# A change to a kernel

A Trainium2 kernel in raw Bass. Each change is traced through the code before it is run; then its result is given, and at the end why.

## The inputs

From the reference program:

~~~python
D_MODEL = 1024
BATCH = 1
SEQ = 512
DEPTH = 1
CHUNK = 64
Q_BLOCK = 128
EPS = 1e-6
D_MIX = D_MODEL
SB_WIDTH = D_MIX // 2
SB_HEADS = 8
SB_HEAD_DIM = SB_WIDTH // SB_HEADS
GLA_WIDTH = D_MIX - SB_WIDTH
GLA_HEADS = 4
GLA_DV = GLA_WIDTH // GLA_HEADS
GLA_DK = GLA_DV // 2
GLA_KEY_WIDTH = GLA_HEADS * GLA_DK
GLA_GATE_RANK = 16
GLA_GATE_TAU = 16.0
IN_SIZES = (SB_WIDTH, SB_WIDTH, SB_WIDTH,
            GLA_KEY_WIDTH, GLA_KEY_WIDTH, GLA_WIDTH,
            GLA_GATE_RANK,
            GLA_WIDTH)
D_IN_PROJ = SB_WIDTH * 3 + GLA_KEY_WIDTH * 2 + GLA_WIDTH + GLA_GATE_RANK + GLA_WIDTH
PEER_HEADS = 8
PEER_N_KEYS = 128
PEER_N_EXPERTS = PEER_N_KEYS * PEER_N_KEYS
PEER_QUERY_DIM = 256
PEER_HALF = PEER_QUERY_DIM // 2
PEER_TOPK = 16
PEER_TOKEN_BLOCK = 128
kernel_name = "hybrid_sb_gla_peer_adaln_block"
_drawn_inputs = setup_inputs
def setup_inputs(seed: int = 0) -> dict:
    key = jax.random.key(seed)
    ks = jax.random.split(key, 16)
    d = D_MODEL
    nrm = jax.random.normal
    return {
        "x": nrm(ks[0], (BATCH, SEQ, d), jnp.float32),
        "c": nrm(ks[1], (BATCH, d), jnp.float32),
        "w_ada": nrm(ks[2], (DEPTH, d, 6 * d), jnp.float32) * (0.5 * d ** -0.5),
        "b_ada": nrm(ks[3], (DEPTH, 6 * d), jnp.float32) * 0.05,
        "w_in": nrm(ks[4], (DEPTH, d, D_IN_PROJ), jnp.float32) * d ** -0.5,
        "w_gla_gate_up": nrm(ks[5], (DEPTH, GLA_GATE_RANK, GLA_KEY_WIDTH), jnp.float32) * GLA_GATE_RANK ** -0.5,
        "b_gla_gate": nrm(ks[6], (DEPTH, GLA_KEY_WIDTH), jnp.float32) * 0.1,
        "g_sb_norm": 1.0 + 0.02 * nrm(ks[7], (DEPTH, SB_WIDTH), jnp.float32),
        "g_gla_norm": 1.0 + 0.02 * nrm(ks[8], (DEPTH, GLA_WIDTH), jnp.float32),
        "w_out": nrm(ks[9], (DEPTH, D_MIX, d), jnp.float32) * D_MIX ** -0.5,
        "w_peer_q": nrm(ks[10], (DEPTH, d, PEER_HEADS * PEER_QUERY_DIM), jnp.float32) * d ** -0.5,
        "peer_keys_a": nrm(ks[11], (DEPTH, PEER_HEADS, PEER_N_KEYS, PEER_HALF), jnp.float32) * PEER_HALF ** -0.5,
        "peer_keys_b": nrm(ks[12], (DEPTH, PEER_HEADS, PEER_N_KEYS, PEER_HALF), jnp.float32) * PEER_HALF ** -0.5,
        "peer_u": nrm(ks[13], (DEPTH, PEER_N_EXPERTS, d), jnp.float32) * d ** -0.5,
        "peer_v": nrm(ks[14], (DEPTH, PEER_N_EXPERTS, d), jnp.float32) * PEER_HEADS ** -0.5,
        "g_final": 1.0 + 0.02 * nrm(ks[15], (d,), jnp.float32),
    }
def setup_inputs(seed=0):
    import zlib
    import numpy as np
    out = dict(_drawn_inputs(seed))
    spreads = {}
    factors = {'b_gla_gate': 6.65,
     'g_sb_norm': 125.22,
     'g_gla_norm': 196.848,
     'g_final': 23.561,
     'w_peer_q': 8.0,
     'peer_keys_a': 8.0,
     'peer_keys_b': 8.0,
     'peer_u': 8.0,
     'peer_v': 8.0}
    for name, (base, spread) in spreads.items():
        noise = np.random.default_rng([zlib.crc32(name.encode()), seed]).standard_normal(out[name].shape)
        drawn = base * np.exp(spread * noise) if base else spread * noise
        out[name] = __import__('jax').numpy.asarray(drawn.astype(out[name].dtype))
    for name, factor in factors.items():
        out[name] = (out[name] * factor).astype(out[name].dtype)
    return out
~~~

## The kernel

This version passes the check below. Parts that the changes do not touch are left out, as marked.

~~~python
from contextlib import ExitStack
import concourse.bass as bass
from concourse import mybir
from concourse.bass import ds
F32 = mybir.dt.float32
F32R = mybir.dt.float32r
BF16 = mybir.dt.bfloat16
U32 = mybir.dt.uint32
I32 = mybir.dt.int32
ALU = mybir.AluOpType
ACT = mybir.ActivationFunctionType
AX = mybir.AxisListType
P = 128
D, T = 1024, 512
KD = D // P
TB = T // P
EPS = 1e-6
SB_HEADS, SB_DH = 8, 64
GLA_HEADS, GLA_DK, GLA_DV, GLA_CHUNK, GLA_RANK, GLA_TAU = 4, 64, 128, 64, 16, 16.0
GLA_PAIRS = GLA_HEADS // 2
N_CHUNKS = T // GLA_CHUNK
PEER_HEADS, N_KEYS, TOPK = 8, 128, 16
SBQ, SBK, GLQ, GLK, GLR, N_PROJ = 0, 4, 8, 10, 12, 16
FRONT_PROJ = GLR
NEG = -3.0e38
MASKED = -1.0e30
CONSTS = 11
FILLS = 4
PAIR_ROWS = [(a, TOPK // (a + 1)) for a in range(TOPK)]
PAIR_START = [sum(n for _, n in PAIR_ROWS[:a]) for a in range(TOPK)]
N_PAIRS = sum(n for _, n in PAIR_ROWS)
PLACE_BITS = 14
N_EXPERTS = N_KEYS * N_KEYS
assert N_EXPERTS == 1 << PLACE_BITS and N_PAIRS << PLACE_BITS < 1 << 24
NEAR = TOPK // 2
NEAR_PAIRS = sum(NEAR // (a + 1) for a in range(NEAR))
PAIR_PARTS = [*((a, 1, 0, NEAR // (a + 1)) for a in range(4)), (4, 4, 0, 1),
              *((a, 1, NEAR // (a + 1), TOPK // (a + 1) - NEAR // (a + 1)) for a in range(5)), (5, 3, 1, 1), (8, 8, 0, 1)]
PICKS = PEER_HEADS * TOPK
G_TOK = 32
G_CELLS = N_EXPERTS * G_TOK
ROW_TOK = P
DENSE = T - ROW_TOK
DENSE_TILES = DENSE // P
G_TILES = DENSE // G_TOK
LOOSE_TILES = 2
LOOSE = LOOSE_TILES * P
SPREADS = LOOSE_TILES * TOPK
TURN_START = [0, 6, 16, 26, 36, 46, 56, 66, 80]
# ... lines 50 to 55 stand in the diff
            return n0 + max(0, b - b0) * (n1 - n0) // (b1 - b0)
    return PICKS
ROW_BLOCK = [next(b for b in range(2 * N_KEYS) if rows_by(b + 1) > q) for q in range(PICKS)]
def turns(eng, n, body):
    body(0)
    with eng.Fori(1, n) as i:
        body(i)
def wait_count(eng, sem, count):
    if not isinstance(count, int) or count > 0:
        eng.wait_ge(sem, count)
def keep_warm(pe, ones, bank, count):
    for n in range(count):
        pe.matmul(bank[:, 0:P], ones[:], ones[:], start=True, stop=True)
class Projections:
    PAIR = 2
    def __init__(self, nc, ctx, io):
        sb = lambda n, d: ctx.enter_context(nc.sbuf_tensor(n, [P, KD, P], d))
        sem = lambda n: ctx.enter_context(nc.semaphore(n))
        slots = range(self.PAIR)
        self.io = io
        self.raw = [sb(f"w_proj{n}", F32) for n in slots]
        self.hi = [sb(f"w_proj_hi{n}", F32R) for n in slots]
        self.lo = [sb(f"w_proj_lo{n}", F32R) for n in slots]
        self.w_in = [sem(f"w_proj_in{n}") for n in slots]
        self.hi_done, self.lo_done, self.prod, self.kept = sem("w_hi_done"), sem("w_lo_done"), sem("proj_done"), sem("proj_kept")
    def load(self, sp, c):
        n = c % self.PAIR
        if c >= self.PAIR:
            sp.wait_ge(self.lo_done, c - self.PAIR + 1)
        sp.dma_start(self.raw[n][:], self.io["w_proj"][c]).then_inc(self.w_in[n], 16)
    def high(self, act, c):
        n = c % self.PAIR
        act.wait_ge(self.w_in[n], 16 * (c // self.PAIR + 1))
        if c >= self.PAIR:
            act.wait_ge(self.prod, c - self.PAIR + 1)
            act.wait_ge(self.lo_done, c - self.PAIR + 1)
        act.copy(self.hi[n][:], self.raw[n][:]).then_inc(self.hi_done, 1)
    def low(self, eng, c):
        n = c % self.PAIR
        eng.wait_ge(self.hi_done, c + 1)
        if c >= self.PAIR:
            eng.wait_ge(self.prod, c - self.PAIR + 1)
        eng.tensor_tensor(self.lo[n][:], self.raw[n][:], self.hi[n][:].bitcast(F32), ALU.subtract).then_inc(self.lo_done, 1)
    def products(self, pe, c, out, h_hi, h_lo, rows):
        n = c % self.PAIR
        for k in rows:
            pe.matmul(out, self.hi[n][:, k], h_hi[:, k], start=(k == 0), stop=False)
            pe.matmul(out, self.hi[n][:, k], h_lo[:, k], start=False, stop=False)
            last = pe.matmul(out, self.lo[n][:, k], h_hi[:, k], start=False, stop=(k == KD - 1))
        if KD - 1 in rows:
            last.then_inc(self.prod, 1)
def front_stage(nc, io, keep, t16, v8, gx, proj):
    with ExitStack() as ctx:
        sb = lambda n, s, d=F32: ctx.enter_context(nc.sbuf_tensor(n, s, d))
        pb = lambda n, s: ctx.enter_context(nc.psum_tensor(n, s, F32))
        spent = keep["spent"]
        def sem(n):
            spent.append(ctx.enter_context(nc.semaphore(n)))
            return spent[-1]
        xT, mod, h_hi, h_lo = keep["xT"], keep["mod"], keep["h_hi"], keep["h_lo"]
        TURNS, PAIR = FRONT_PROJ // 2, proj.PAIR
        N_ADA, HALF = 3 * KD, KD // 2
        PER_TURN = [3, 2, 3, 2, 3]
        first_of = [KD + sum(PER_TURN[:j]) for j in range(TURNS)]
        BY_TURN = [range(first_of[j], first_of[j + 1]) for j in range(TURNS - 1)]
        BY_VALUE = dict(zip((KD, KD + 2, KD + 4), range(first_of[TURNS - 1], N_ADA)))
        column = lambda u, part: u + part * KD if u < KD else 2 * u + part
        c_row = sb("c_row", [P, D])
        dots = sb("mod_dots", [P, 6 * KD])
        b_cols = sb("b_cols", [P, 6 * KD])
        AR, VR, XQ = 4, 4, 4
        w_ada = [sb(f"w_ada{n}", [P, 2, D]) for n in range(AR)]
        sq = sb("sq_x", [P, 4, T])
        rstd = sb("rstd_x", [P, T])
        scaled = sq
# ... lines 131 to 294 left out
        def _(dve):
# ... lines 296 to 332 left out
            for k in range(KD):
# ... lines 334 to 347 left out
                elif k + 1 < KD:
# ... lines 349 to 437 left out
class LinearOperands:
    SCALAR_STEPS, VECTOR_STEPS = 8, 8 + 4 * GLA_PAIRS
    def __init__(self, nc, ctx, t16, gx):
        sb = lambda n, s: ctx.enter_context(nc.sbuf_tensor(n, s, F32, side="right"))
        sem = lambda n: ctx.enter_context(nc.semaphore(n))
# ... lines 443 to 455 left out
    def scalar_step(self, act, n):
        if n == 0:
            act.activation(self.mag[:], self.x[:], ACT.Abs).then_inc(self.log, 1)
        elif n == 1:
            act.wait_ge(self.log, 1)
            act.activation(self.mag[:], self.mag[:], ACT.Exp, scale=-1.0).then_inc(self.log, 1)
        elif n == 2:
            act.wait_ge(self.log, 2)
            act.activation(self.mag[:], self.mag[:], ACT.Ln, bias=1.0).then_inc(self.log, 1)
        elif n == 3:
            act.wait_ge(self.chain, 8)
            act.activation(self.q_in[:], self.k_mid[:], ACT.Exp, scale=1.0 / GLA_TAU).then_inc(self.exps, 1)
        elif n == 4:
            act.wait_ge(self.exps, 1)
            act.activation(self.k_mid[:], self.k_mid[:], ACT.Exp, scale=-1.0 / GLA_TAU).then_inc(self.exps, 1)
        elif n == 5:
            last_row = self.bc[:].rearrange("p a (c t) -> p a c t", c=N_CHUNKS)[:, :, :, GLA_CHUNK - 1]
            act.activation(self.carry[:], last_row, ACT.Exp, scale=1.0 / GLA_TAU).then_inc(self.exps, 1)
        elif n == 6:
            act.activation(self.k_dec[:], self.k_dec[:], ACT.Exp, scale=1.0 / GLA_TAU).then_inc(self.exps, 1)
        elif n == 7:
            act.wait_ge(self.exps, 3)
            act.activation(self.q_st[:], self.bc[:], ACT.Exp, scale=1.0 / GLA_TAU).then_inc(self.exps, 1)
    def vector_step(self, dve, n):
# ... lines 480 to 484 left out
        elif n == 1:
            dve.wait_ge(self.chain, 1)
            dve.tensor_tensor(self.x[:], self.x[:], self.mag[:], ALU.subtract).then_inc(self.chain, 1)
        elif n < 4:
# ... lines 489 to 492 left out
        elif n < 8:
# ... lines 494 to 502 left out
        else:
# ... lines 504 to 508 left out
            elif kind < 3:
# ... lines 510 to 513 left out
def stick_breaking(nc, io, keep, t16, v8, catT, operands, proj, blank, g_dram):
    with ExitStack() as ctx:
        sb = lambda n, s, d=F32: ctx.enter_context(nc.sbuf_tensor(n, s, d))
        pb = lambda n, s: ctx.enter_context(nc.psum_tensor(n, s, F32))
        sem = lambda n: ctx.enter_context(nc.semaphore(n))
        ND, IN_FLIGHT, LAG = SB_HEADS // 2 * TB, TB, 2
# ... lines 520 to 551 left out
        def _(pe):
            def scores(d):
                p, s = place(d)
                if d >= IN_FLIGHT:
                    pe.wait_ge(w_done, d - IN_FLIGHT + 1)
# ... lines 557 to 667 left out
def gated_linear(nc, io, keep, t16, v8, catT, operands):
    with ExitStack() as ctx:
        sb = lambda n, s, d=F32: ctx.enter_context(nc.sbuf_tensor(n, s, d))
        pb = lambda n, s: ctx.enter_context(nc.psum_tensor(n, s, F32))
        sem = lambda n: ctx.enter_context(nc.semaphore(n))
# ... lines 673 to 744 left out
        def _(pe):
# ... lines 746 to 779 left out
            for c in range(NC):
# ... lines 781 to 788 left out
                if c >= 1:
                    pe.wait_ge(st_done, GLA_PAIRS * c)
                    for h in range(GLA_HEADS):
# ... lines 792 to 796 left out
                        elif h >= GLA_HEADS - 2:
                            last.then_inc(inter, 1)
def mixer_back(nc, io, keep, t16, v8, gx, catT, query, up):
    with ExitStack() as ctx:
        sb = lambda n, s, d=F32: ctx.enter_context(nc.sbuf_tensor(n, s, d))
        pb = lambda n, s: ctx.enter_context(nc.psum_tensor(n, s, F32))
        sem = lambda n: ctx.enter_context(nc.semaphore(n))
# ... lines 804 to 979 left out
class UpProducts:
    RING, LEAD, AHEAD, DEEP, FIRST = 4, 2, 3, 6, 2
    def __init__(self, nc, ctx, io, keep):
        sem = lambda n: ctx.enter_context(nc.semaphore(n))
# ... lines 984 to 1051 left out
class PickedRows:
    RING = 4
    def __init__(self, nc, ctx, io):
        sb = lambda n, s, d=F32: ctx.enter_context(nc.sbuf_tensor(n, s, d))
        sem = lambda n: ctx.enter_context(nc.semaphore(n))
# ... lines 1057 to 1064 left out
    def gather(self, pool, q):
# ... lines 1066 to 1069 left out
        pool.indirect_dma_start(out=self.row[n][:].rearrange("p a d -> p (a d)"), out_offset=None, in_=self.table,
                                in_offset=bass.IndirectOffsetOnAxis(ap=self.index[:, q:q + 1], axis=0)).then_inc(self.row_in[n], 16)
# ... lines 1072 to 1098 left out
class Picks:
    def __init__(self, nc, ctx, life, rows):
        sb = lambda n, s, d=F32: ctx.enter_context(nc.sbuf_tensor(n, s, d))
        sem = lambda n: life.enter_context(nc.semaphore(n))
        self.rows = rows
        self.expert, self.gate = sb("expert", [P, DENSE_TILES, PICKS]), sb("gate", [P, TB, PICKS])
        self.cell, self.owed = sb("gate_cell", [P, LOOSE_TILES, PICKS], U32), sb("gate_owed", [P, LOOSE_TILES, PICKS])
# ... lines 1106 to 1143 left out
    def owe(self, dve, g):
        return dve.tensor_tensor(self.owed[:, :, self.own(g)], self.gate[:, 1:1 + LOOSE_TILES, self.own(g)], self.twins[:], ALU.add)
def retrieval(nc, life, io, keep, picks, up, rows, h_row, query, g_dram, spread):
    with ExitStack() as ctx:
        sb = lambda n, s, d=F32: ctx.enter_context(nc.sbuf_tensor(n, s, d))
        pb = lambda n, s: ctx.enter_context(nc.psum_tensor(n, s, F32))
        sem = lambda n: life.enter_context(nc.semaphore(n))
        h_hi, h_lo, ident = keep["h_hi"], keep["h_lo"], keep["ident"]
        expert, gate = picks.expert, picks.gate
# ... lines 1153 to 1161 left out
        rest = sb("rest", [P, 2, TB, N_KEYS])
        top = sb("top_keys", [P, 2, TB, TOPK])
        idx = sb("top_idx", [P, 2, TB, TOPK], U32)
        num = sb("top_num", [P, 2, TB, TOPK])
        cand = sb("cand", [P, TB, N_PAIRS])
        cnum = sb("cand_num", [P, TB, N_PAIRS], I32)
        crest = sb("cand_rest", [P, TB, N_PAIRS])
        ctop = sb("cand_top", [P, TB, TOPK])
        cpos = sb("cand_pos", [P, TB, TOPK], U32)
        cplace = sb("cand_place", [P, TB, TOPK], I32)
        board = sb("match_board", [P, LOOSE_TILES * TOPK * (PICKS - 2 * TOPK)])
        near, far = TB * NEAR * NEAR_PAIRS, TB * (TOPK - NEAR) * N_PAIRS
        hits = [board[:, 0:near].bitcast(I32).rearrange("p (b k n) -> p b k n", b=TB, k=NEAR),
                board[:, near:near + far].bitcast(I32).rearrange("p (b k n) -> p b k n", b=TB, k=TOPK - NEAR)]
        ex = picks.ex
        picked = sb("picked", [P, TB, TOPK])
        ps_q = query["ps"]
        ps_s = [pb(f"ps_s{s}", [P, T]) for s in range(2)]
        ps_h = [pb(f"ps_h{s}", [P, T]) for s in range(2)]
        iota_done, ident_done, h_turned, h_kept = sem("iota50_done"), sem("ident_r_done"), sem("h_turned"), sem("h_row_kept")
        w_in = [sem(f"wq_in{s}") for s in range(2)]
        wq_hi, wq_lo, q_done = query["hi"], query["lo"], query["done"]
        q_kept, s_done, s_copied, s_read = sem("q_kept"), sem("s_done"), sem("s_copied"), sem("s_read")
        chain, e_in, e_done = sem("topk_chain"), sem("exp_in"), picks.e_done
        LAST = PEER_HEADS - 1
        Q_AT, S_AT = 1, 3
        IOTAS = TOPK + 1 + P // G_TOK * (1 + LOOSE_TILES) + 1
        def ticks(h):
            return [(t, TURN_START[h] + t) for t in range(TURN_START[h + 1] - TURN_START[h])]
        def sync(sp):
            def load_keys(h):
                for s in range(2):
                    sp.wait_ge(s_done, h)
                    sp.dma_start(keys[s][:], io[("keys_a", "keys_b")[s]][h]).then_inc(k_in[s], 16)
            def load_query(h):
                for s in range(2):
                    if h > 1:
                        sp.wait_ge(wq_lo, (h - 1) * 2 + s + 1)
                    sp.dma_start(w[s][:], io["w_q"][h * 2 + s]).then_inc(w_in[s], 16)
            load_query(1)
            for b in range(up.FIRST, up.DEEP):
                up.load(sp, b)
            for h in range(PEER_HEADS):
                for t, b in ticks(h):
                    if t == 0 and h < LAST:
                        load_keys(h + 1)
                    if t == 1 and h + 2 <= LAST:
                        load_query(h + 2)
                    up.sync_at(sp, b)
        def gpsimd(pool):
            for a in range(TOPK):
                pool.memset(place[:, 0, 0, a:a + 1], float(PAIR_START[a] * N_EXPERTS)).then_inc(iota_done, 1)
            pool.iota(place[:, 1, 0], pattern=[[N_EXPERTS, TOPK]], base=0, channel_multiplier=0,
                      allow_small_or_imprecise_dtypes=True).then_inc(iota_done, 1)
            for a in range(P // G_TOK):
                part = slice(a * G_TOK, (a + 1) * G_TOK)
                pool.wait_ge(iota_done, TOPK + 1 + a * (1 + LOOSE_TILES))
                pool.iota(picks.offset[part], pattern=[[0, LOOSE_TILES]], base=0, channel_multiplier=1,
                          allow_small_or_imprecise_dtypes=True).then_inc(iota_done, 1)
                for b in range(LOOSE_TILES):
                    pool.wait_ge(iota_done, TOPK + 2 + a * (1 + LOOSE_TILES) + b)
                    pool.memset(picks.token[part, b:b + 1], float((b * (P // G_TOK) + a) * G_CELLS)).then_inc(iota_done, 1)
            pool.wait_ge(iota_done, IOTAS - 1)
            pool.tensor_tensor(picks.token[:], picks.token[:], picks.offset[:], ALU.add).then_inc(iota_done, 1)
            q = 0
            for g in range(PEER_HEADS):
                for n in range(SPREADS):
                    at = SPREAD_AT + SPREAD_PACE * g + (SPREAD_PACE - SPREAD_REST) * n / SPREADS
                    while q < PICKS and gather_at(q) < at + (SPREAD_REST if n == 0 else 0):
                        rows.gather(pool, q)
                        q += 1
                    pool.wait_ge(up.mul, int(at) - 1)
                    spread_gate(pool, g, n)
            while q < PICKS:
                rows.gather(pool, q)
                q += 1
        def gather_at(q):
            return 7 if q < rows.RING else ROW_BLOCK[q - rows.RING + 1] + 1
        def spread_gate(pool, g, n):
            b, j = n // TOPK, g * TOPK + n % TOPK
            if n == 0:
# ... lines 1243 to 1248 stand in the diff
            def query_of(h, s):
                pe.wait_ge(wq_lo, h * 2 + s + 1)
                pe.wait_ge(q_kept, h * 2)
                for k in range(KD):
                    pe.matmul(ps_q[s][:], w_hi[s][:, k], h_hi[:, k], start=(k == 0), stop=False)
                    pe.matmul(ps_q[s][:], w_hi[s][:, k], h_lo[:, k], start=False, stop=False)
                    last = pe.matmul(ps_q[s][:], w_lo[s][:, k], h_hi[:, k], start=False, stop=(k == KD - 1))
                last.then_inc(q_done, 1)
            def scores_of(h):
                if h > 0:
                    pe.wait_ge(s_copied, h * 2)
                pe.wait_ge(q_kept, h * 2 + 2)
                for s in range(2):
                    pe.wait_ge(k_in[s], h * 16 + 16)
                    for b in range(TB):
                        last = pe.matmul(ps_s[s][:, b * P:(b + 1) * P], q[s][:, b * P:(b + 1) * P], keys[s][:], start=True, stop=True)
                last.then_inc(s_done, 1)
            scores_of(0)
            pe.wait_ge(ident_done, 1)
            for c in range(2):
                for k in range(4):
                    out = ps_h[c][:, k * P:(k + 1) * P]
                    pe.matmul(out, h_hi[:, 4 * c + k, 0:ROW_TOK], ident_r[:], start=True, stop=False)
                    last = pe.matmul(out, h_lo[:, 4 * c + k, 0:ROW_TOK], ident_r[:], start=False, stop=True)
                last.then_inc(h_turned, 1)
            for h in range(PEER_HEADS):
                for t, b in ticks(h):
                    up.product(pe, b)
                    if h < LAST and Q_AT <= t < Q_AT + 2:
                        query_of(h + 1, t - Q_AT)
                    if h < LAST and t == S_AT:
                        scores_of(h + 1)
        def scalar(act):
            def soft(h):
                act.wait_ge(e_in, h + 1)
                act.activation(ex[:], ex[:], ACT.Exp).then_inc(e_done, 1)
            def query_high(h):
                for s in range(2):
                    act.wait_ge(w_in[s], h * 16)
                    act.wait_ge(q_done, h * 2 + s - 1)
                    act.wait_ge(wq_lo, h * 2 + s - 1)
                    act.copy(w_hi[s][:], w[s][:]).then_inc(wq_hi, 1)
            def keep_query(h, s):
                act.wait_ge(q_done, h * 2 + s + 1)
                if h > 0:
                    act.wait_ge(s_done, h)
                act.copy(q[s][:], ps_q[s][:]).then_inc(q_kept, 1)
            def keep_scores(h):
                act.wait_ge(s_done, h + 1)
                if h > 0:
                    act.wait_ge(s_read, h)
                for s in range(2):
                    act.copy(scores[:, s], ps_s[s][:].rearrange("p (b k) -> p b k", b=TB)).then_inc(s_copied, 1)
            for s in range(2):
                keep_query(0, s)
            for b in range(up.FIRST):
                up.high(act, b)
            keep_scores(0)
            for b in range(up.FIRST, up.AHEAD):
                up.high(act, b)
            query_high(1)
            for c in range(2):
                act.wait_ge(h_turned, c + 1)
                act.copy(h_row[:, c * T:(c + 1) * T], ps_h[c][:]).then_inc(h_kept, 1)
            for h in range(PEER_HEADS):
                for t, b in ticks(h):
                    up.scalar_before(act, b)
                    if h < LAST and Q_AT < t <= Q_AT + 2:
                        keep_query(h + 1, t - Q_AT - 1)
                    if h < LAST and t == S_AT + 1:
                        keep_scores(h + 1)
                    up.scalar_after(act, b)
                    if t == 1 and h > 0:
                        soft(h - 1)
                    rows.scalar_at(act, b)
                    if t == S_AT + 1 and h + 2 <= LAST:
                        query_high(h + 2)
            soft(LAST)
        def vector(dve):
# ... lines 1328 to 1334 left out
            def turn(h):
# ... lines 1336 to 1354 left out
                for s, b in both:
                    note(dve.max(top[:, s, b, 0:8], scores[:, s, b]))
# ... lines 1357 to 1359 left out
                for s, b in both:
                    note(dve.match_replace(rest[:, s, b], top[:, s, b, 0:8], scores[:, s, b], NEG))
                    note(dve.max_index(idx[:, s, b, 0:8], top[:, s, b, 0:8], scores[:, s, b]))
# ... lines 1363 to 1367 left out
                if g >= 0:
                    picks.gates_of(dve, g)
                    note(picks.places_of(dve, g))
                for s, b in both:
                    note(dve.max(top[:, s, b, 8:16], rest[:, s, b]))
                settle(0.37)
                if g >= 0:
                    note(picks.columns_of(dve, g))
                if g == 0:
                    note(dve.tensor_copy(picks.owed[:, :, 0:TOPK], gate[:, 1:1 + LOOSE_TILES, 0:TOPK]))
                if g > 0:
                    note(picks.equal_picks(dve, g, board))
                for s, b in both:
                    note(dve.max_index(idx[:, s, b, 8:16], top[:, s, b, 8:16], rest[:, s, b]))
                settle(0.46)
                if g >= 0:
                    note(picks.jumps_of(dve, g))
                if g > 0:
                    note(picks.equal_gates(dve, g, board))
# ... lines 1387 to 1390 left out
                for a, rows_of in ((0, 1), (1, 1), (2, 1), (3, 1), (4, 1), (5, 3), (8, 8)):
                    n = PAIR_ROWS[a][1]
                    pair_sum(cand[:, :, PAIR_START[a]:PAIR_START[a] + rows_of * n], top, a, rows_of, 0, n)
# ... lines 1394 to 1396 left out
                if g >= 0:
                    note(picks.cells_of(dve, g))
                if g > 0:
                    note(picks.equal_sums(dve, g, board))
                note(dve.tensor_tensor(num[:], num[:], place[:].broadcast_to([P, 2, TB, TOPK]), ALU.add))
                settle(0.56)
                if g == 0:
                    dve.sem_inc(picks.summed, 1)
                if g > 0:
                    note(picks.owe(dve, g))
# ... lines 1407 to 1413 left out
                if g > 0:
                    dve.sem_inc(picks.summed, 1)
# ... lines 1416 to 1444 left out
            for h in range(PEER_HEADS):
                turn(h)
            picks.gates_of(dve, LAST)
        return {"sync": sync, "gpsimd": gpsimd, "tensor": tensor, "scalar": scalar, "vector": vector}
def dense_gates(nc, life, keep, picks, up, rows, h_row, g_dram, g_stored):
    with ExitStack() as ctx:
        sb = lambda n, s, d=F32: ctx.enter_context(nc.sbuf_tensor(n, s, d))
        pb = lambda n, s: ctx.enter_context(nc.psum_tensor(n, s, F32))
        sem = lambda n: life.enter_context(nc.semaphore(n))
# ... lines 1454 to 1477 left out
        FIRST = TURN_START[PEER_HEADS]
        OPENING = 3
        LAST = PEER_HEADS - 1
# ... lines 1481 to 1486 left out
        def vector(dve):
# ... lines 1488 to 1492 left out
            def late_gates(x):
                if x < 4:
                    (picks.places_of, picks.columns_of, picks.jumps_of, picks.cells_of)[x](dve, LAST).then_inc(late, 1)
                elif x < 7:
                    (picks.equal_picks, picks.equal_gates, picks.equal_sums)[x - 4](dve, LAST, board).then_inc(late, 1)
                else:
                    picks.owe(dve, LAST).then_inc(late, 1)
                dve.wait_ge(late, x + 1)
            link(dve.tensor_copy(whole, picks.expert[:, TILE]))
# ... lines 1502 to 1512 left out
            for x in range(N_BATCH):
# ... lines 1514 to 1529 left out
                if x == PER_TILE - 1:
                    dve.sem_inc(picks.summed, 1)
# ... lines 1532 to 1534 left out
        def tensor(pe):
            up.product(pe, FIRST)
            pe.wait_ge(chain, 4)
            pe.wait_ge(picks.chain, 3 * PEER_HEADS)
            for n in range(3):
                src = picks.gate[:, 1 + TILE] if n == 2 else ij[:, n]
# ... lines 1541 to 1593 left out
                    act.wait_ge(g_done, f + 1)
                    at = f * PER % G_TOK
                    act.copy(tile[n % 2][:, :, at:at + PER], ps_g[f % PB][:].rearrange("p t i -> p i t")).then_inc(g_kept, 1)
            for b in range(HOT_END, GATED):
                up.scalar_before(act, b)
                up.scalar_after(act, b)
                rows.scalar_at(act, b)
        def sync(sp):
            for b in range(FIRST, FIRST + OPENING):
                up.sync_at(sp, b)
            for x in range(N_BATCH):
                for b in blocks_at(x):
                    up.sync_at(sp, b)
                if x % PER_TILE == PER_TILE - 1:
                    n = x // PER_TILE
                    out = g_dram[(LOOSE // G_TOK + n) * G_CELLS:(LOOSE // G_TOK + n + 1) * G_CELLS].rearrange("(p n) o -> p (n o)", p=P)
                    sp.wait_ge(g_kept, (x + 1) * FPB)
                    sp.dma_start(out, tile[n % 2][:].rearrange("p i t -> p (i t)")).then_inc(g_stored[n % 2], 16)
            for b in range(HOT_END, GATED):
                up.sync_at(sp, b)
        return {"sync": sync, "gpsimd": gpsimd, "tensor": tensor, "scalar": scalar, "vector": vector}
def experts(nc, life, io, keep, up, rows, h_row, g_dram, g_stored, spread):
    with ExitStack() as ctx:
        sb = lambda n, s, d=F32: ctx.enter_context(nc.sbuf_tensor(n, s, d))
        pb = lambda n, s: ctx.enter_context(nc.psum_tensor(n, s, F32))
        sem = lambda n: life.enter_context(nc.semaphore(n))
        xT, mod, ident = keep["xT"], keep["mod"], keep["ident"]
        VS, AS, WS = 3, 4, 3
        HC, QUAD = D // 2, 4
        v_raw = [sb(f"v_raw{n}", [P, D]) for n in range(VS)]
        v_hi = [sb(f"v_hi{n}", [P, D], F32R) for n in range(VS)]
        v_lo = [sb(f"v_lo{n}", [P, D], F32R) for n in range(VS)]
        wt = [*(sb(f"act{n}", [P, DENSE]) for n in range(AS - 2)), *up.act[0:2]]
        w_hi = [sb(f"w_hi{n}", [P, DENSE], F32R) for n in range(WS)]
        w_lo = [sb(f"w_lo{n}", [P, DENSE], F32R) for n in range(WS)]
        gates = [sb(f"gates{n}", [P, G_TILES, QUAD, G_TOK]) for n in range(2)]
        flat = lambda t: t[:].rearrange("p k e -> p (k e)")
        x_nat = [flat(t) for t in up.raw]
        up.splits.close()
        over = lambda n: ctx.enter_context(nc.sbuf_tensor(n, [P, D], F32, side="right"))[:]
        gate2, g_fin = over("gate2_rows"), over("g_final_rows")
        y_row, squared, y_pair = rows.y[:], rows.row[0][:, 1], [rows.row[n][:, 1] for n in (1, 2)]
        total, rstd = sb("square_sums", [P, TB]), sb("rstd_rows", [P, TB])
        ps_y = [[pb(f"ps_y{b}{c}", [P, HC]) for c in range(2)] for b in range(DENSE_TILES)]
        ps_a = up.ps
        v_in = [sem(f"v_in{n}") for n in range(VS)]
        a_in = [sem(f"a_in{n}") for n in range(AS)]
        g_in = [sem(f"g_in{n}") for n in range(2)]
        fin_in, stored = sem("g_final_in"), sem("stored")
        vhi, vlo, v_mul, w_done, whi, wlo = sem("v_hi_done"), sem("v_lo_done"), sem("v_mul"), sem("w_gated"), sem("w_hi_done"), sem("w_lo_done")
        extra, extra_kept = sem("extra_done"), sem("extra_kept")
        y_done, x_done, chain = sem("y_done"), sem("x2_done"), sem("x2_chain")
        sq_done, ln_done, rstd_done, o_done = sem("sq_y_done"), sem("ln_y_done"), sem("rstd_y_done"), sem("out_done")
        OPENING = N_KEYS - GATED
        EXTRAS = 2 + 2 * TB
        out_row = [r[:, 0] for r in rows.row]
        BY_TILE = N_KEYS - WS
        block_ok = lambda b: 0 <= b < N_KEYS
        def sync(sp):
            def load_v(i):
                if i >= VS:
                    sp.wait_ge(vlo, i - VS + 1)
                sp.dma_start(v_raw[i % VS][:], io["v"][i]).then_inc(v_in[i % VS], 16)
            def load_gates(g):
                if g >= 2:
                    sp.wait_ge(w_done, QUAD * (g - 1))
                src = g_dram.rearrange("(a p i t) o -> p a i (t o)", a=G_TILES, p=P, t=G_TOK)[:, :, g * QUAD:(g + 1) * QUAD]
                sp.dma_start(gates[g % 2][:], src).then_inc(g_in[g % 2], 16)
            def load_act(i):
                sp.wait_ge(up.stored[i % up.RING], 16 * (i // up.RING + 1))
                if i >= AS:
                    sp.wait_ge(wlo, i - AS + 1)
                sp.dma_start(wt[i % AS][:], up.acts[i]).then_inc(a_in[i % AS], 16)
            for i in range(-OPENING, N_KEYS):
                if i < 0:
                    up.sync_at(sp, N_KEYS + i)
                    if i == -OPENING:
                        for n in range(2):
                            sp.wait_ge(g_stored[n], 16 * (P // G_TOK // 2))
                        sp.wait_ge(spread, 16 * SPREADS * PEER_HEADS)
                        load_gates(0)
                        load_v(0)
                    if i == 1 - OPENING:
                        load_act(0)
                        load_act(1)
                        load_v(1)
                    if i == 2 - OPENING:
                        load_v(2)
                    if i == 3 - OPENING:
                        load_gates(1)
                    if i == -1:
                        sp.wait_ge(up.stored[0], 16 * (N_KEYS // up.RING))
                        load_act(2)
                    continue
                if i < 2:
                    up.store(sp, N_KEYS - 2 + i)
                if i == 0:
                    sp.wait_ge(up.stored[1], 16 * (N_KEYS // up.RING))
                    load_act(3)
                if i == 2:
                    sp.wait_ge(up.mul, N_KEYS)
                    sp.dma_start(g_fin, io["g_final"].broadcast_to([P, D])).then_inc(fin_in, 16)
                if block_ok(i + 3):
                    load_v(i + 3)
                if block_ok(i + 4):
                    load_act(i + 4)
                if i % QUAD == 2 and i + 6 < N_KEYS:
                    load_gates((i + 6) // QUAD)
            for b in range(TB):
                sp.wait_ge(o_done, b + 1)
                sp.dma_start(io["out"][b], out_row[b]).then_inc(stored, 16)
            sp.wait_ge(stored, 16 * TB)
        def gpsimd(pool):
            pass
        def scalar(act):
            def split_v(i):
                act.wait_ge(v_in[i % VS], 16 * (i // VS + 1))
                if i >= VS:
                    act.wait_ge(v_mul, i - VS + 1)
                    act.wait_ge(vlo, i - VS + 1)
                act.copy(v_hi[i % VS][:], v_raw[i % VS][:]).then_inc(vhi, 1)
            def w_high(i):
                act.wait_ge(w_done, i + 1)
                if i >= WS:
                    act.wait_ge(v_mul, i - WS + 1)
                act.copy(w_hi[i % WS][:], wt[i % AS][:]).then_inc(whi, 1)
            def keep_extra(n):
                act.wait_ge(extra, n + 1)
                half = slice(n % 2 * HC, n % 2 * HC + HC)
                to = gate2[:, half] if n < 2 else x_nat[(n - 2) // 2][:, half]
                act.copy(to, ps_a[n % 2][:]).then_inc(extra_kept, 1)
            def squares(b):
                act.wait_ge(x_done, b + 1)
                act.activation(squared, x_nat[b], ACT.Square, accum_out=total[:, b:b + 1]).then_inc(sq_done, 1)
                act.wait_ge(sq_done, b + 1)
                act.activation(total[:, b:b + 1], total[:, b:b + 1], ACT.Ln, bias=keep["eps"][:], scale=1.0 / D).then_inc(ln_done, 1)
                act.wait_ge(ln_done, b + 1)
                act.activation(rstd[:, b:b + 1], total[:, b:b + 1], ACT.Exp, scale=-0.5).then_inc(rstd_done, 1)
            for i in range(-OPENING, N_KEYS):
                if i <= 0:
                    up.scalar_before(act, N_KEYS + i)
                if i < 0:
                    up.scalar_after(act, N_KEYS + i)
                if block_ok(i + 2):
                    split_v(i + 2)
                    w_high(i + 2)
                if 0 <= i < EXTRAS:
                    keep_extra(i)
                if i < 0:
                    rows.scalar_at(act, N_KEYS + i)
                if i > 0:
                    rows.scalar_at(act, N_KEYS + i - 1)
                if N_KEYS + i == ROW_BLOCK[PICKS - 1] + 2:
                    act.preload_act_table_set("natural_log_exp_and_others")
            squares(0)
            for b in range(1, TB):
                squares(b)
        def vector(dve):
            def w_low(i):
# ... lines 1753 to 1833 left out
                pe.wait_ge(vlo, i + 1)
                pe.wait_ge(wlo, i + 1)
                for b in range(DENSE_TILES):
                    last = tile_products(i, b, range(2))
                last.then_inc(v_mul, 1)
            def last_products(b, cols):
                for i in range(BY_TILE, N_KEYS):
                    pe.wait_ge(vlo, i + 1)
                    pe.wait_ge(wlo, i + 1)
                    last = tile_products(i, b, cols)
                last.then_inc(y_done, 1)
            def turned(n):
                if n >= 2:
                    pe.wait_ge(extra_kept, n - 1)
                else:
                    pe.wait_ge(up.act_done, N_KEYS - 1 + n)
                for c in range(4):
                    k = n % 2 * 4 + c
                    out = ps_a[n % 2][:, c * P:(c + 1) * P]
                    if n < 2:
                        col = mod[:, 5 * KD + k:5 * KD + k + 1].broadcast_to([P, P])
                        last = pe.matmul(out, col, ident[:], start=True, stop=True)
                    else:
                        b = (n - 2) // 2
                        last = pe.transpose(out, xT[:, k, b * P:(b + 1) * P], ident[:])
                last.then_inc(extra, 1)
            for b in range(GATED, N_KEYS):
                up.product(pe, b)
            for i in range(BY_TILE):
                if i < EXTRAS:
                    turned(i)
                v_products(i)
            for b in range(DENSE_TILES - 1):
                last_products(b, range(2))
            for c in range(2):
                last_products(DENSE_TILES - 1, range(c, c + 1))
        return {"sync": sync, "gpsimd": gpsimd, "tensor": tensor, "scalar": scalar, "vector": vector}
def program(nc, io):
    with ExitStack() as top:
        sb = lambda n, s, d=F32: top.enter_context(nc.sbuf_tensor(n, s, d))
        keep = {
            "xT": sb("xT", [P, KD, T]), "mod": sb("mod", [P, 6 * KD]), "gains": sb("gains", [P, KD]),
            "ones": sb("ones", [P, P]), "pair_ones": sb("pair_ones", [P, P]),
            "ident": sb("ident", [P, P]), "iota": sb("iota", [P, P]), "eps": sb("eps", [P, 1]),
        }
        g_dram = nc.dram_tensor("gate_tiles", [G_TILES * G_CELLS, 1], F32, kind="Internal").ap()
        keep["filled"] = top.enter_context(nc.semaphore("gates_filled"))
        keep["spent"] = []
        keep["w_out_in"] = top.enter_context(nc.semaphore("w_out_in"))
        with ExitStack() as mix:
            msb = lambda n, s, d=F32: mix.enter_context(nc.sbuf_tensor(n, s, d, side="right"))
            for n in ("h_hi", "h_lo"):
                keep[n] = sb(n, [P, KD, T], F32R)
            t16, v8, gx = msb("t16", [P, N_PROJ, T]), msb("v8", [P, 2, TB, T]), msb("gate_x", [P, GLA_PAIRS, T])
            with ExitStack() as weights:
                for n, d in (("neg_ones_r", F32R), ("neg_tri_r", F32R), ("ident_b", BF16), ("future", BF16)):
                    keep[n] = weights.enter_context(nc.sbuf_tensor(n, [P, P], d))
                proj = Projections(nc, weights, io)
                front_stage(nc, io, keep, t16, v8, gx, proj)
                catT = msb("catT", [P, TB, T])
                linear = mix.enter_context(ExitStack())
                operands = LinearOperands(nc, linear, t16, gx)
                blank = linear.enter_context(nc.sbuf_tensor("blank", [P, D], F32, side="right"))
                stick_breaking(nc, io, keep, t16, v8, catT, operands, proj, blank, g_dram)
            up = UpProducts(nc, top, io, keep)
            keys = [sb(f"keys{s}", [P, N_KEYS]) for s in range(2)]
            out_weights = mix.enter_context(ExitStack())
            keep["w_out"] = out_weights.enter_context(nc.sbuf_tensor("w_out_raw", [P, KD, KD, P], F32))
            gated_linear(nc, io, keep, t16, v8, catT, operands)
            linear.close()
            query_banks = top.enter_context(ExitStack())
            query = {
                "ps": [query_banks.enter_context(nc.psum_tensor(f"ps_q{s}", [P, T], F32, side="right")) for s in range(2)],
                **{n: top.enter_context(nc.semaphore(f"query_{n}")) for n in ("hi", "lo", "done")},
                "keys": keys, "keys_in": [top.enter_context(nc.semaphore(f"keys_in{s}")) for s in range(2)],
            }
            mixer_back(nc, io, keep, t16, v8, gx, catT, query, up)
        acts = nc.dram_tensor("activations", [N_KEYS, P, DENSE], F32, kind="Internal").ap()
        spread = top.enter_context(nc.semaphore("gates_spread"))
        g_stored = [top.enter_context(nc.semaphore(f"g_stored{n}")) for n in range(2)]
        up.buffers(nc, top, acts)
        rows = PickedRows(nc, top, io)
        h_row = sb("h_row", [P, D])
        with ExitStack() as front:
            picks = Picks(nc, front, top, rows)
            first = retrieval(nc, top, io, keep, picks, up, rows, h_row, query, g_dram, spread)
            query_banks.close()
            second = dense_gates(nc, top, keep, picks, up, rows, h_row, g_dram, g_stored)
        third = experts(nc, top, io, keep, up, rows, h_row, g_dram, g_stored, spread)
        block = top.enter_context(nc.Block())
        @block.sync
        def _(sp):
            for stage in (first, second, third):
                stage["sync"](sp)
        @block.gpsimd
        def _(pool):
            for stage in (first, second, third):
                stage["gpsimd"](pool)
        @block.tensor
        def _(pe):
            for stage in (first, second, third):
                stage["tensor"](pe)
        @block.scalar
        def _(act):
            for stage in (first, second, third):
                stage["scalar"](act)
        @block.vector
        def _(dve):
            for stage in (first, second, third):
                stage["vector"](dve)
def kernel(**inputs):
    import numpy as np
    import concourse.bacc as bacc
    from concourse.bass_utils import run_bass_kernel_spmd
    nc = bacc.Bacc("TRN2", target_bir_lowering=False, num_devices=1)
    arrays = laid_out(np, inputs)
    io = {n: nc.dram_tensor(f"in_{n}", a.shape, mybir.dt.from_np(a.dtype), kind="ExternalInput").ap() for n, a in arrays.items()}
    io["out"] = nc.dram_tensor("out_0", (TB, P, D), F32, kind="ExternalOutput").ap()
    program(nc, io)
    r = run_bass_kernel_spmd(nc, [{f"in_{n}": a for n, a in arrays.items()}], core_ids=[0])
    out = r.results[0]["out_0"]
    return np.ascontiguousarray(out).reshape(1, T, D)
def laid_out(np, inputs):
    get = lambda n: np.asarray(inputs[n])
    chunks = lambda w, n: w.reshape(KD, P, w.shape[1] // n, n).transpose(2, 1, 0, 3)
    cols = lambda v: v.reshape(-1, P).T
    w_in = get("w_in")[0]
    at = np.cumsum([0, 512, 512, 512, 256, 256, 512, GLA_RANK, 512])
    part = [w_in[:, a:b] for a, b in zip(at[:-1], at[1:])]
    sq, sk, sv, gq, gk, gv, lr, gr = part
    w_ada = get("w_ada")[0].T.reshape(6 * KD, P, D)
    order = [*(n for k in range(KD) for n in (k, KD + k)), *range(2 * KD, 6 * KD)]
    arrays = {
        "xT": get("x")[0].T.reshape(KD, P, T).transpose(1, 0, 2),
        "c_row": get("c")[0].reshape(1, D),
        "w_ada": w_ada[order].reshape(3 * KD, 2, P, D).transpose(0, 2, 1, 3),
        "b_ada": cols(get("b_ada")[0]),
        "gains": np.concatenate([cols(get("g_sb_norm")[0]), cols(get("g_gla_norm")[0])], axis=1),
        "w_proj": chunks(np.concatenate([sq, sk, gq, gk, gr], axis=1), P),
        "w_lr": chunks(lr, GLA_RANK)[0],
        "w_values": np.concatenate([sv.reshape(KD, P, T), gv.reshape(KD, P, T)]),
        "gate_up": get("w_gla_gate_up")[0],
        "b_gate": cols(get("b_gla_gate")[0]),
        "w_out": chunks(get("w_out")[0], P).transpose(1, 0, 2, 3),
        "w_q": chunks(get("w_peer_q")[0], P),
        "keys_a": get("peer_keys_a")[0].transpose(0, 2, 1),
        "keys_b": get("peer_keys_b")[0].transpose(0, 2, 1),
        "u": get("peer_u")[0].reshape(N_KEYS, P, KD, P).transpose(0, 3, 2, 1),
        "uv_rows": np.concatenate([get("peer_u")[0], get("peer_v")[0]], axis=1),
        "v": get("peer_v")[0].reshape(N_KEYS, P, D),
        "g_final": get("g_final").reshape(1, D),
    }
    return {n: np.ascontiguousarray(a) for n, a in arrays.items()}
~~~

## The check

Each version is built for the chip and then run in the instruction-level simulator with its race detector on. The run must end, and the outputs must be finite and agree with the reference within bounds. A version can fail by a data race, a semaphore race, a deadlock, NaN or inf, wrong values, a read of memory that it has not written, or a refusal by the build. The simulator fills memory that was never written with NaN and refuses most reads of bytes that still belong to an earlier tile.

## Change 1, to the kernel above

~~~diff
--- before.py
+++ after.py
@@ -50,6 +50,7 @@
 GATED, HOT_END = 121, 110
 ROW_PACE = [(10, 0), (24, 9), (56, 20), (80, 26), (128, 57), (248, PICKS)]
 SPREAD_AT, SPREAD_PACE, SPREAD_REST = 13, 13.2, 1
+IN_FLIGHT = 2
 def rows_by(b):
     for (b0, n0), (b1, n1) in zip(ROW_PACE, ROW_PACE[1:]):
         if b < b1:
@@ -1243,6 +1244,8 @@
                 pool.wait_ge(picks.summed, g + 1)
                 if g > 0:
                     pool.wait_ge(spread, 16 * SPREADS * g)
+            elif g * SPREADS + n >= IN_FLIGHT:
+                pool.wait_ge(spread, 16 * (g * SPREADS + n - IN_FLIGHT + 1))
             pool.indirect_dma_start(out=g_dram, out_offset=bass.IndirectOffsetOnAxis(ap=picks.cell[:, b, j:j + 1], axis=0),
                                     in_=picks.owed[:, b, j:j + 1], in_offset=None).then_inc(spread, 16)
         def tensor(pe):
~~~

### Trace

1. Hunk one adds a module constant `IN_FLIGHT = 2`. Hunk two, in `spread_gate`, adds an `elif` to `if n == 0:`. For other `n` it puts a Pool wait on `spread` before the scatter into `g_dram`. No buffer, PSUM bank, shape or index changes.

2. The name comes first. `stick_breaking` binds its own local `ND, IN_FLIGHT, LAG`, so its `pe.wait_ge(w_done, d - IN_FLIGHT + 1)` keeps the local value TB. `spread_gate` has no such local in the printed lines and reads the module value 2. The names do not clash.

3. Constants: LOOSE_TILES = 2 and TOPK = 16 give SPREADS = 32. With PEER_HEADS = 8 there are 256 scatters, and each does `.then_inc(spread, 16)`. Write m = g * 32 + n. The new wait asks for 16 * (m - 1) when n > 0 and m >= 2.

4. First trips, g = 0. At n = 0 the wait is on `picks.summed` >= 1, and scatter 0 is issued. At n = 1, m = 1 is below 2, so there is no wait and scatter 1 is issued. At n = 2, m = 2 and the wait is `spread` >= 16, with scatters 0 and 1 both issued for a possible total of 32. At n = 3 the wait is 32 with 48 issued.

5. Can the wait hang? It asks for 16 * (m - 1), and the m scatters issued earlier on the same queue supply 16 * m. At m = 255 it asks for 4064 of 4080. The threshold is always one scatter short of what is already issued, and those scatters need no later Pool instruction. The existing `pool.wait_ge(up.mul, int(at) - 1)` is reached in the same program order. Pool may run later, which also delays gathers, but the new wait depends on no gather or consumer. No cycle arises from it.

6. Which increments can satisfy 16 at m = 2? Scatter 0 was not waited for before scatter 1 went out. The Trainium skill's page on DMA bandwidth and descriptors says the 16 increments are separate +1 writes from engines that finish independently. It adds that two DMAs in flight on one semaphore can pass such a wait before the earlier one has landed. Ten from scatter 0 and six from scatter 1 make 16. The value therefore does not identify scatter 0.

7. Does an earlier line close this? Being on one Pool queue does not close it; that same page says completion is not ordered by the queue. Interleaved `rows.gather` calls increment `row_in[n]`, another semaphore, and at g = 0 none is issued between scatter 0 and scatter 1. The `picks.summed` wait applies only at n = 0. Nothing printed waits for the older scatter alone.

8. Middle trip, g = 3. At n = 0, m = 96 and `pool.wait_ge(spread, 16 * SPREADS * g)` asks for 1536, exactly everything issued, so it is unambiguous. At n = 1, m = 97 and the wait is 1536 again, already met; it is harmless. At n = 2, m = 98 and the wait is 1552, while scatters 96 and 97 are both possibly in flight after 1536. The ambiguity returns. At n = 31, m = 127, the wait is 2016 with 2032 issued. The same holds at g = 7, n = 31.

9. The waits of the previous code on `spread` differ in kind. The one at n = 0 and the final `sp.wait_ge(spread, 16 * SPREADS * PEER_HEADS)` of 4096 each ask for the full total issued before the next scatter, so only all increments together can meet them. Other DMA streams in the printed code use one semaphore per slot: `w_in[s]`, `v_in[i % VS]`, `a_in[i % AS]`, `row_in[n]`. The new wait leaves that pattern.

10. Does the ambiguity also corrupt data? Within one g, no printed buffer is reused on the strength of the new wait: `picks.owed` and `picks.cell` columns are distinct per (b, j), and `load_gates` still waits for 4096. The group boundary wait at n = 0 is unchanged. Scatters of one group could overlap already, and the new wait only narrows that. Values should stay right, and no new data race or unwritten read appears.

11. Legality: a Pool wait with a plain integer threshold is the same form as its neighbours, and no operand changes.

12. Weighing: deadlock, values, memory and build all close. What remains is the semaphore itself. From m = 2 onwards a wait for 16 * (m - 1) can be met by mixed increments of scatters m - 2 and m - 1, with no ordering between them. The pacing wait has no data consequence, but the race detector checks the semaphore on its own account, and the first place is g = 0, n = 2. The forecast is a semaphore race; the remaining doubt is whether the detector treats scatters of one Pool queue as completing in order.

Verdict before the run: it fails with a semaphore race (chance of passing: 13 in 100).

### Result

The version failed with a semaphore race.

~~~text
SemaphoreRace: Pool (I-4251) waits for semaphore $218 gates_spread >= 16, which can be met by Pool (I-4243) (incremented it to 16) and also by Pool (I-4247) (incremented it to 32): on hardware the wait may pass after either.
~~~

## Trying a fix

Step 6 found it: `gates_spread` >= 16 fits I-4243, scatter 0 (to 16), and I-4247, scatter 1 (to 32). A repair must count everything issued; draining each pair does so, caps flight at two, and keeps the shared semaphore and its 4096 wait.

~~~diff
--- before.py
+++ after.py
@@ -1245,6 +1245,6 @@
                 if g > 0:
                     pool.wait_ge(spread, 16 * SPREADS * g)
-            elif g * SPREADS + n >= IN_FLIGHT:
-                pool.wait_ge(spread, 16 * (g * SPREADS + n - IN_FLIGHT + 1))
+            elif n % IN_FLIGHT == 0:
+                pool.wait_ge(spread, 16 * (g * SPREADS + n))
             pool.indirect_dma_start(out=g_dram, out_offset=bass.IndirectOffsetOnAxis(ap=picks.cell[:, b, j:j + 1], axis=0),
                                     in_=picks.owed[:, b, j:j + 1], in_offset=None).then_inc(spread, 16)
~~~

At each even n above 0, m scatters were issued and the wait asks for all 16 * m increments; scatter m follows it on Pool. No mixture can satisfy it early. SPREADS is 32, so pairs never cross a group, and the n = 0 waits still match. No semaphore or memory is added. Pool waits only for scatters already issued, so a deadlock is unlikely; left-out code remains the small doubt. Chance of passing: 94 in 100.

The patched version passed the check.

The run confirms that the message is gone and that nothing else fails; the patched version was not run on a chip. The patch cures the fault with more order than needed: an even scatter now also waits for the one just before it, an overlap the change allowed. "A repair must count everything issued" is too wide: with a semaphore per slot, a wait may leave the newer scatter uncounted on the other.

## Why change 1 failed

A wait for at least a count names the DMAs it counts only if every other increment on that semaphore is ordered after the wait or after the counted increments. At g = 0, n = 2 the increments of scatter 1 are ordered after neither: scatter 1 is issued before the wait, and nothing waited for scatter 0 first. This rests on the message and on the Trainium skill's DMA page. Before the change no wait on `spread` stood inside a group, and both remaining waits ask for full totals. On a chip the pacing would be loose, not the values wrong (not run).

The trace in hindsight. The forecast was right. Step 6 decided it, with step 4's count of 16 wanted against 32 issued. Step 12 is too wide in "From m = 2 onwards": at g > 0, n = 1 (m = 33, 65 and so on) the new wait repeats the total already awaited at n = 0, as step 8 itself found for m = 97. Step 9's "Other DMA streams in the printed code use one semaphore per slot" fails on `stored`, one semaphore for TB output DMAs, awaited only at `16 * TB`. The result settles the doubt at the end of step 12: the detector does not take scatters of one Pool queue as completing in order.

To carry over. When a pacing wait is added to DMAs that share one semaphore, look at each increment already issued that the threshold leaves out. It is safe if it is ordered after the increments that the threshold counts, as at g > 0, n = 1, where the wait at n = 0 stands between them. If it is not so ordered, the count does not name the earlier DMA; a threshold equal to everything issued so far leaves out no such increment.
